# A change to a kernel

A Trainium2 kernel in raw Bass. Each change is traced through the code before it is run; then its result is given, and at the end why.

## The inputs

From the reference program:

~~~python
D_MODEL = 1024
BATCH = 1
SEQ = 256
DEPTH = 2
F32 = jnp.float32
N_EVEN = (DEPTH + 1) // 2
N_ODD = DEPTH // 2
EPS = 1e-6
ROPE_THETA = 500000.0
HG_DIM = 128
HG_WIDTH = D_MODEL // 2
HG_HEADS = HG_WIDTH // HG_DIM
HG_CHUNK = 64
NSA_HD = 64
NSA_WIDTH = D_MODEL // 2
NSA_HEADS = NSA_WIDTH // NSA_HD
NSA_KV = 2
CMP_LEN = 32
CMP_STRIDE = 16
CMP_HIDDEN = 256
SEL_LEN = 64
SEL_TOPN = 8
NSA_WINDOW = 512
NSA_QBLOCK = 64
FORCE_BONUS = 1e4
SWA_HD = 64
SWA_HEADS = D_MODEL // SWA_HD
SWA_KV = 2
SWA_WINDOW = 128
SWA_QBLOCK = 128
N_GROUPS = 4
EXP_PER_GROUP = 8
N_EXPERTS = N_GROUPS * EXP_PER_GROUP
TOP_K = 2
EXPERT_FF = 512
MOE_BLOCK = 256
EV_PROJ = 4 * HG_WIDTH + NSA_WIDTH + 6 * NSA_KV * NSA_HD + 3 * NSA_HEADS
OD_PROJ = SWA_HEADS * SWA_HD + 2 * SWA_KV * SWA_HD
kernel_name = 'hybrid_hgrn2_nsa_swa_hmoe'
~~~

The reference program's inputs, by name, type and shape:

~~~text
x: float32 [1, 256, 1024]
ev_norm: float32 [1, 1024]
ev_w_in: float32 [1, 1024, 3352]
hg_lb_logits: float32 [2, 512]
hg_out_gain: float32 [1, 128]
nsa_q_gain: float32 [1, 64]
nsa_k_gain: float32 [1, 3, 64]
nsa_cmp_pe: float32 [1, 2, 32, 64]
nsa_cmp_w1: float32 [1, 2, 2048, 256]
nsa_cmp_w2: float32 [1, 2, 256, 64]
ev_w_out: float32 [1, 1024, 1024]
od_norm: float32 [1, 1024]
od_w_in: float32 [1, 1024, 1280]
swa_q_gain: float32 [1, 64]
swa_k_gain: float32 [1, 64]
swa_sinks: float32 [1, 16]
od_w_out: float32 [1, 1024, 1024]
moe_norm: float32 [2, 1024]
moe_w_grp: float32 [2, 1024, 4]
moe_b_grp: float32 [2, 4]
moe_w_exp: float32 [2, 1024, 32]
moe_b_exp: float32 [2, 32]
moe_w_gate: float32 [2, 32, 1024, 512]
moe_w_up: float32 [2, 32, 1024, 512]
moe_w_down: float32 [2, 32, 512, 1024]
~~~

## The kernel

This version passes the check below. Parts that the changes do not touch are left out, as marked.

~~~python
from contextlib import ExitStack
import numpy as np
import concourse.bass as bass
from concourse import mybir
P = 128
S = 256
TT = S // P
D = 1024
KD = D // P
EPS = 1e-6
HG_H, HG_D = 4, 128
HGW = HG_H * HG_D
HD = 64
NH, NG = 8, 2
CMP_LEN, CMP_STRIDE, CMP_HID = 32, 16, 256
NCMP = S // CMP_STRIDE - CMP_LEN // CMP_STRIDE + 1
# ... lines 17 to 19 left out
CAP = 32
QE = 4
# ... lines 22 to 39 left out
NEG = -1.0e30
# ... lines 41 to 49 left out
    at, out = 0, {}
# ... lines 51 to 64 left out
def build(nc, weights, small, table, x_in, xT_in, out):
    F, I32, U32 = mybir.dt.float32, mybir.dt.int32, mybir.dt.uint32
    ALU, ACT, AX = mybir.AluOpType, mybir.ActivationFunctionType, mybir.AxisListType
    ctx = ExitStack()
    with ctx:
        def sb(name, shape, dt=F):
            return ctx.enter_context(nc.sbuf_tensor(name, shape, dt))
        def sem(name):
            return ctx.enter_context(nc.semaphore(name))
# ... lines 74 to 78 left out
        probT = sb("probT", [P, 2, 1024])
# ... lines 80 to 87 left out
        hT = side[2][:, 0:2048].rearrange("p (k t) -> p k t", k=KD)
        prob = side[2][:, 2048:4096].rearrange("p (b c) -> p b c", b=2)
        at = 0
        def piece(shape, names, **sizes):
            nonlocal at
            n = int(np.prod(shape))
# ... lines 94 to 100 stand in the diff
        kcT = piece([2, 2, 16], "g j n", g=2, j=2)
        assert at <= CW
        scr = sb("scr", [P, TT * 12 * HD])
        gate = sb("gate", [P, TT, NH, 3])
# ... lines 105 to 109 left out
        PS = ctx.enter_context(nc.psum_tensor("PS", [P, 8, 512], F))
        cat = xn
# ... lines 112 to 117 left out
        decay = prob[:, 0, :]
        mixed = prob[:, 1, :]
        hv = cat[:, :, 0:HGW]
        hgate = hk[:, :, :].rearrange("p h t -> p (h t)").rearrange("p (a n) -> p a n", a=TT)
# ... lines 122 to 128 stand in the diff
        hidden_parts = scr[:, 1280:1536]
        squares = xn[:, 1, 512:1024]
        qT_free = qT[:, NH // 2:, :].rearrange("p a t -> p (a t)")
        vbd = qT_free[:, 0:512].rearrange("p (g h d) -> p g h d", g=2, h=4)
        pcT = qT_free[:, 512:1024].rearrange("p (g a t) -> p g a t", g=2, a=TT)
        flat = heads[:, :, :, :].rearrange("p a h d -> p (a h d)")
        kcd = flat[0:16, 768:1024].rearrange("p (g r d) -> p g r d", g=2, r=2)
        pc = flat[:, 1024:1280].rearrange("p (a h n) -> p a h n", a=TT, h=NH)
# ... lines 137 to 149 left out
        def tb(name, parts=P):
            return TB[0:parts, TABLE[name][0]:TABLE[name][1]]
        ident = tb("id")
        ST, _ = columns([("ssq", 2), ("var", 2), ("rs", 2), ("nt", 8), ("eps", 1), ("lbm", 4), ("lbe", 8),
# ... lines 154 to 158 left out
        def s(name, parts=P):
            return st[0:parts, ST[name][0]:ST[name][1]]
# ... lines 161 to 168 left out
        chunk_done = sem("chunk_done")
        zeroed = sem("zeroed")
# ... lines 171 to 177 left out
        hq_ready, gates_read = sem("hq_ready"), sem("gates_read")
# ... lines 179 to 181 left out
        hv_ready, hgate_ready, hgate_gained = sem("hv_ready"), sem("hgate_ready"), sem("hgate_gained")
# ... lines 183 to 185 left out
        head_sq, head_ssq, head_rs, heads_ready = (sem("head_sq"), sem("head_ssq"), sem("head_rs"),
# ... lines 187 to 189 left out
        blocks_ready, cmp_parts, cmp_hid, cmp_gelu = (sem("blocks_ready"), sem("cmp_parts"), sem("cmp_hid"),
                                                      sem("cmp_gelu"))
# ... lines 192 to 204 stand in the diff
        m_pick, m_pickw_turned, m_pickT = sem("m_pick"), sem("m_pickw_turned"), sem("m_pickT")
        m_gathered, m_gatherT = sem("m_gathered"), sem("m_gatherT")
# ... lines 207 to 213 left out
        units = even_units + odd_units
        U1 = len(even_units)
# ... lines 216 to 221 left out
        G1 = len(even_groups)
        def key_slot(u, h):
            layer, b = units[u][0:2]
            return 2 * b + h // 4 if layer == 0 else h // 8
        def width(u):
            return P if units[u][2] == 0 else S
# ... lines 228 to 235 stand in the diff
            def first_piece(h):
                a, b = h * CW // HG_H, (h + 1) * CW // HG_H
# ... lines 238 to 309 left out
        def _(pool):
            pool.memset(s("eps"), EPS).then_inc(zeroed, 1)
            pool.wait_ge(zeroed, 1)
            pool.memset(scT[:, :, :, :], 0.0).then_inc(zeroed, 1)
            pool.wait_ge(zeroed, 2)
            pool.memset(lrest, 0.0).then_inc(zeroed, 1)
            pool.wait_ge(zeroed, 3)
            pool.memset(kT_lo[64:P, :, :], 0.0).then_inc(zeroed, 1)
# ... lines 318 to 333 stand in the diff
                m = 1 << (lv - 1)
                a = lsum.rearrange("p h (n b m) -> p (h n) b m", b=2, m=m)
                r = lrest.rearrange("p h (n b m) -> p (h n) b m", b=2, m=m)
                nb = HG_H * S // (2 * m)
                pool.wait_ge(decay_ready, lv)
                pool.tensor_tensor(r[:, :, 0, :], r[:, :, 0, :], a[:, :, 1, m - 1:m].broadcast_to([P, nb, m]),
                                   ALU.add).then_inc(pool_step, 1)
                n += 1
                pool.wait_ge(pool_step, n)
                pool.tensor_tensor(a[:, :, 1, :], a[:, :, 1, :], a[:, :, 0, m - 1:m].broadcast_to([P, nb, m]),
                                   ALU.add).then_inc(sums_ready, 1)
                pool.wait_ge(sums_ready, lv)
            for t in range(TT):
                pool.wait_ge(hgate_ready, t + 1)
                pool.tensor_tensor(hgate[:, t, :].rearrange("p (h d) -> p h d", h=HG_H),
                                   hgate[:, t, :].rearrange("p (h d) -> p h d", h=HG_H),
                                   sm("hgg").unsqueeze(1).broadcast_to([P, HG_H, HG_D]),
# ... lines 351 to 360 stand in the diff
                pe.wait_ge(w_landed[even_slot(c)], 16 * (c // NRING + 1))
# ... lines 362 to 384 left out
            def project(w, bank, t, n, ks=range(KD)):
                for k in ks:
                    mm = pe.matmul(PS[:, bank, 0:n], hT[:, k, t * P:(t + 1) * P], w[:, k, 0:n],
                                   start=(k == 0), stop=(k == KD - 1))
                return mm
# ... lines 390 to 420 left out
            def scores(u):
                if u >= 1:
                    pe.wait_ge(masked, u)
                _, _, t, h0, n = units[u]
                for j in range(n):
                    h = h0 + j
                    kT = kT_hi if h % 2 else kT_lo
                    mm = pe.matmul(scores_at(u, j), qT[:, h // 2, t * P:(t + 1) * P],
# ... lines 429 to 435 stand in the diff
                    mm = pe.transpose(PS[:, 2 + c // 4, (c % 4) * P:(c % 4 + 1) * P],
# ... lines 437 to 453 stand in the diff
                pe.wait_ge(heads_ready, q + 1)
                for p_ in range(4):
                    mm = pe.transpose(PS[:, bank, p_ * P:(p_ + 1) * P],
                                      heads[:, t, lo + 2 * p_:lo + 2 * p_ + 2, :].rearrange("p a d -> p (a d)"), ident)
                mm.then_inc(q_turned, 1)
            def turn_keys(layer):
                ks, kb = (4, 2) if layer == 0 else (2, 0)
                pe.wait_ge(heads_ready, TT if layer == 0 else G1 + TT)
                for k in range(ks):
                    for t in range(TT):
                        mm = pe.transpose(PS[:, kb + k // 2, (k % 2) * S + t * P:(k % 2) * S + (t + 1) * P],
                                          kdup[:, t, k, :, :].rearrange("p a d -> p (a d)"), ident)
                mm.then_inc(k_turned, 1)
            def keys_read(layer):
# ... lines 468 to 486 stand in the diff
                return project(w, groups[q][4], groups[q][0], n)
            def project_first():
                w = ring[:, 0, :].rearrange("p (h k n) -> p h k n", h=HG_H, k=KD)
# ... lines 490 to 595 left out
            pe.wait_ge(hv_ready, 2)
# ... lines 597 to 623 stand in the diff
                    o = PS[:, 6 + t, h * P:(h + 1) * P]
                    if t == 1:
# ... lines 626 to 647 stand in the diff
                for k in range(KD):
                    mm = pe.matmul(PS[:, 7 if n else 5, 0:256], hT[:, k, P:2 * P], w[:, k, at:at + 256],
                                   start=(k == 0), stop=(k == KD - 1))
                mm.then_inc(chunk_done if n else quarter_done, 1)
            def turn_last(u, n):
                pe.wait_ge(x_ready, 5 * (u // 2) + 4 + n)
                for k in (4 + 2 * n, 5 + 2 * n):
                    tr = pe.transpose(PS[:, 0 if n else 3, (k % 2) * P:(k % 2 + 1) * P],
                                      x[:, 1, k * P:(k + 1) * P], ident)
                tr.then_inc(last_turned if n else hT_turned, 1)
# ... lines 658 to 751 left out
            end0 = experts(0, 0)
# ... lines 753 to 759 left out
            heads_of(w, G1, 256).then_inc(heads_projected, 1)
            heads_of(w, G1 + 1, 256).then_inc(chunk_done, 1)
            wq0 = cols(odd_landed(1, end0))
            heads_of(wq0, G1 + 2, 512).then_inc(heads_projected, 1)
            wq1 = cols(odd_landed(2, end0))
# ... lines 765 to 805 stand in the diff
        def _(act):
            steps = [0]
            def link(ins):
                steps[0] += 1
                ins.then_inc(act_step, 1)
                act.wait_ge(act_step, steps[0])
            def banks(b, n):
                return PS[:, b:b + n, :].rearrange("p b c -> p (b c)")
            def rsqrt(dst, src, done, scale=1.0, bias=0.0):
                link(act.activation(dst, src, ACT.Ln, bias=bias, scale=scale))
                act.activation(dst, dst, ACT.Exp, scale=-0.5).then_inc(done, 1)
# ... lines 817 to 901 left out
            def evacuate_queries(n, q, bank):
                act.wait_ge(q_turned, n)
                t, lo = groups[q][0:2]
                act.activation(qT[:, lo // 2:lo // 2 + 4, t * P:(t + 1) * P],
                               PS[:, bank, :].rearrange("p (a t) -> p a t", a=4), ACT.Copy).then_inc(q_read, 1)
            def evacuate_keys(layer):
                ks, kb = (4, 2) if layer == 0 else (2, 0)
                act.wait_ge(k_turned, layer + 1)
                act.activation(kT_hi[64:P, 0:ks, :].rearrange("p a t -> p (a t)"),
                               PS[64:P, kb:kb + ks // 2, :].rearrange("p b c -> p (b c)"),
                               ACT.Copy).then_inc(kT_act, 1)
            def exps(u):
                act.wait_ge(shifted, u + 1)
                n, b = units[u][4], u % 2
                w = width(u)
                if units[u][0] == 1:
                    es = s("es")[:, 8 * (u % 4):8 * (u % 4) + n]
# ... lines 919 to 936 stand in the diff
            take_heads(1, chunk_done, 3)
            head_rsqrt(1)
            decays(3)
            act.wait_ge(chunk_done, 4)
            act.activation(hidden_parts, PS[:, 5, 0:S], ACT.Copy).then_inc(gate_parts_ready, 1)
            decays(4)
            act.wait_ge(gates_done, 1)
            act.activation(gate[:, :, :, :].rearrange("p a h b -> p a (h b)"),
                           PS[:, 5, S:S + 64].rearrange("p (a n) -> p a n", a=TT)[:, :, 0:24],
                           ACT.Exp, scale=-1.0).then_inc(gates_read, 1)
# ... lines 947 to 952 left out
            act.preload_act_table(ACT.Gelu_apprx_tanh)
# ... lines 954 to 960 stand in the diff
                for g in range(2):
                    pre = hidden[:, 1, half, g, :].unsqueeze(1).broadcast_to([P, 4, NCMP])
                    ins = act.activation(hcv[:, half, g, :, 0:NCMP], pre, ACT.Gelu_apprx_tanh)
            ins.then_inc(cmp_gelu, 1)
# ... lines 965 to 967 left out
            act.activation(hv[:, 0, :], PS[:, 4, :], ACT.Copy).then_inc(hv_ready, 1)
# ... lines 969 to 974 left out
            act.wait_ge(chunk_done, 8)
            act.activation(hv[:, 1, :], PS[:, 4, :], ACT.Copy).then_inc(hv_ready, 1)
            exps(0)
            act.wait_ge(cmp_shift, 1)
# ... lines 979 to 1011 stand in the diff
                act.wait_ge(x_ready, 5 * layer + 4)
                act.activation(prob[:, 1, 0:768], x[:, 1, 0:768], ACT.Square, accum_out=s("ssqa")).then_inc(ssq_part, 1)
                act.wait_ge(x_ready, 5 * layer + 5)
                act.activation(prob[:, 1, 768:D], x[:, 1, 768:D], ACT.Square,
                               accum_out=s("ssq")[:, 1:2]).then_inc(ssq_ready, 1)
# ... lines 1017 to 1020 left out
                act.activation(xn[:, 1, :], x[:, 1, :], ACT.Copy, scale=s("rs")[:, 1:2]).then_inc(xn_ready, 1)
                act.wait_ge(grp_shift, layer + 1)
                act.activation(s("ge"), s("ge"), ACT.Exp).then_inc(grp_exp, 1)
# ... lines 1024 to 1059 left out
            take_heads(G1 + 2, heads_projected, 4)
            head_rsqrt(G1 + 2)
            take_heads(G1 + 3, heads_projected, 5)
# ... lines 1063 to 1085 stand in the diff
            router(1)
            experts(1, end0)
        @block.vector
        def _(dve):
            steps = [0]
            def link(ins):
                steps[0] += 1
                ins.then_inc(dve_step, 1)
                dve.wait_ge(dve_step, steps[0])
            def tt(o, a, b, op):
                return dve.tensor_tensor(o, a, b, op)
            def last(ap, n):
                return ap.unsqueeze(len(ap.shape)).broadcast_to(list(ap.shape) + [n])
            def mid(ap, n):
                return ap.unsqueeze(1).broadcast_to([ap.shape[0], n, ap.shape[1]])
            def banks(b, n):
                return PS[:, b:b + n, :].rearrange("p b c -> p (b c)")
# ... lines 1103 to 1189 left out
            def head_sums(q):
                n = groups[q][2] - groups[q][1]
                c = 8 * (q % 4)
                dve.wait_ge(head_sq, q + 1)
                link(dve.tensor_reduce(s("hs")[:, c:c + n], squares[:, 0:n * HD].rearrange("p (h d) -> p h d", h=n),
                                       AX.X, ALU.add))
                mean(s("hs")[:, c:c + n], HD, head_ssq)
            def normalise_heads(q):
                t, lo, hi, gains, _ = groups[q]
                n = hi - lo
                dve.wait_ge(head_rs, q + 1)
                h = heads[:, t, lo:hi, :]
                c = 8 * (q % 4)
                refine(s("hr")[:, c:c + n], s("hs")[:, c:c + n], s("nt")[:, 0:n])
                link(tt(h, h, last(s("hr")[:, c:c + n], HD), ALU.mult))
                for a, b, g in gains:
                    ins = tt(heads[:, t, a:b, :], heads[:, t, a:b, :], mid(sm(g), b - a), ALU.mult)
                link(ins)
                tmp = [rots[:, j * 64:j * 64 + n * 8].rearrange("p (h c) -> p h c", h=n) for j in range(4)]
                ins = rope(h, h, mid(tb("cos")[:, t * 8:(t + 1) * 8], n), mid(tb("sin")[:, t * 8:(t + 1) * 8], n),
                           tmp[0:2], tmp[2:4])
                if n < 8:
                    link(ins)
                    for r in range(2):
                        ins = dve.tensor_copy(kdup[:, t, 0:n, r, :], h)
                ins.then_inc(heads_ready, 1)
            def evacuate_keys(layer):
                ks, kb = (4, 2) if layer == 0 else (2, 0)
                dve.wait_ge(k_turned, layer + 1)
                dve.tensor_copy(kT_lo[0:64, 0:ks, :].rearrange("p a t -> p (a t)"),
                                PS[0:64, kb:kb + ks // 2, :].rearrange("p b c -> p (b c)")).then_inc(kT_dve, 1)
# ... lines 1221 to 1223 left out
            normalise_heads(0)
            mix(2)
            take(1)
# ... lines 1227 to 1233 stand in the diff
                    raw = PS[:, 4, (2 * kv + g) * P:(2 * kv + g + 1) * P]
                    half = CMP_STRIDE // 2
                    for hi in range(2):
                        src = raw[:, hi * half:hi * half + NCMP * half].rearrange("p (n l) -> p l n", l=half)
                        ins = tt(blocks[:, kv, hi * half:(hi + 1) * half, g, 0:NCMP], src,
                                 last(pe_[:, kv, hi * half:(hi + 1) * half], NCMP), ALU.add)
            ins.then_inc(blocks_ready, 1)
# ... lines 1241 to 1258 left out
            link(dve.tensor_reduce(s("gs", 16)[:, 0:2], kc_sq, AX.X, ALU.add))
# ... lines 1260 to 1268 left out
            for r in range(2):
                ins = dve.tensor_copy(kcd[:, :, r, :], kcn[:, :, :])
            ins.then_inc(kc_ready, 1)
            evacuate_keys(0)
# ... lines 1273 to 1279 stand in the diff
            def front(u):
                layer, _, t, h0, n = units[u]
                w = width(u)
                b = u % 2
                dve.wait_ge(scored, u + 1)
                if u >= 2:
                    dve.wait_ge(prob_turned, u - 1)
                pr = prob[:, b, :].rearrange("p (h c) -> p h c", h=n)
                mask = tb("causal" if layer == 0 else "window")
                mask = mask[:, P:2 * P] if t == 0 else mask
                rm = s("rmax")[:, 8 * b:8 * b + n]
                sc = banks(0, 2).rearrange("p (h c) -> p h c", h=n)
                for h in range(n):
                    ins = dve.tensor_tensor_reduce(pr[:, h, :], sc[:, h, :], mask, 1.0, 3.0 * NEG, ALU.add, ALU.max,
                                                   rm[:, h:h + 1])
                ins.then_inc(masked, 1)
                dve.wait_ge(masked, u + 1)
                if layer == 1:
                    sk = s("sink8")[:, h0:h0 + n]
# ... lines 1299 to 1325 stand in the diff
            for t in range(TT):
                scores = PS[:, 5, 256 + t * 128:256 + (t + 1) * 128].rearrange("p (h n) -> p h n", h=NH)
                ins = tt(pc[:, t, :, :], scores, mid(tb("cadd")[:, t * 16:(t + 1) * 16], NH), ALU.add)
            link(ins)
# ... lines 1330 to 1379 stand in the diff
                else:
                    n = first_chunk + 1
                    dve.wait_ge(chunk_done, n if iters is None else iters * QC + n)
                xs = x[:, t, half * 512:(half + 1) * 512]
                tt(xs, xs, PS[:, (4 if t else 6) + half, :], ALU.add).then_inc(x_ready, 1)
            def add_quarter(layer, n, first_chunk, iters):
                if n == 0:
                    dve.wait_ge(quarter_done, layer + 1)
                else:
                    c = first_chunk + 2
                    dve.wait_ge(chunk_done, c if iters is None else iters * QC + c)
                xs = x[:, 1, 512 + 256 * n:768 + 256 * n]
                tt(xs, xs, PS[:, 7 if n else 5, 0:256], ALU.add).then_inc(x_ready, 1)
            def evacuate_last(layer, n):
# ... lines 1394 to 1397 left out
                ks = slice(4 + 2 * n, 6 + 2 * n)
# ... lines 1399 to 1410 stand in the diff
                iota = tb("iota").unsqueeze(1).unsqueeze(1).broadcast_to([P, TT, QE, CAP])
                tt(pk, last(rk, CAP), iota, ALU.is_equal).then_inc(m_onehot, 1)
                dve.wait_ge(m_onehot, n)
            def weigh_picks(q, n):
                rk = rank[:, :, bass.ds(QE * q, QE)]
                pk = pick[:, :, :].rearrange("p a (e c) -> p a e c", e=QE)
                tt(pickw[:, :, :].rearrange("p a (e c) -> p a e c", e=QE), pk,
                   last(wexp[:, :, bass.ds(QE * q, QE)], CAP), ALU.mult).then_inc(m_pick, 1)
                dve.tensor_scalar(rk, rk, float(-CAP), None, ALU.add).then_inc(m_lowered, 1)
# ... lines 1420 to 1423 left out
            def choose(layer, t):
# ... lines 1425 to 1441 left out
                link(dve.max_index(at, top, lm))
                link(dve.tensor_scalar(idx, at[:, 0:2], -1.0, 64.0, ALU.mult, ALU.add))
                link(dve.tensor_scalar(o1, rev, idx[:, 0:1], None, ALU.is_equal))
# ... lines 1445 to 1451 stand in the diff
                evacuate_hT(u, 0)
# ... lines 1453 to 1455 left out
                dve.tensor_scalar(s("vara"), s("ssqa"), 1.0 / D, EPS, ALU.mult, ALU.add).then_inc(var_part, 1)
# ... lines 1457 to 1537 left out
            end0 = experts(0, 0)
# ... lines 1539 to 1543 left out
            for q in range(G1, G1 + 3):
# ... lines 1545 to 1572 stand in the diff
    n = w.shape[1]
    w = np.pad(w, ((0, 0), (0, -n % 512)))
    return w.reshape(KD, P, -1, 512).transpose(2, 1, 0, 3).reshape(-1, P, CW)
# ... lines 1576 to 1619 left out
    hgq, hgf, hgi, hgg, nq, kc, vc, ks, vs, kw, vw, gt = [w[:, cut[n]:cut[n + 1]] for n in range(12)]
# ... lines 1621 to 1635 left out
    for layer, base in ((0, MOE0), (1, MOE1)):
# ... lines 1637 to 1654 left out
    for layer in range(2):
# ... lines 1656 to 1669 left out
~~~

## The check

Each version is built for the chip and then run in the instruction-level simulator with its race detector on. The run must end, and the outputs must be finite and agree with the reference within bounds. A version can fail by a data race, a semaphore race, a deadlock, NaN or inf, wrong values, a read of memory that it has not written, or a refusal by the build. The simulator fills memory that was never written with NaN and refuses most reads of bytes that still belong to an earlier tile.

## Change 1, to the kernel above

~~~diff
--- before.py
+++ after.py
@@ -94,7 +94,7 @@
             at += n
             return side[3][:, at - n:at].rearrange("p (%s) -> p %s" % (names, names), **sizes)
         heads = piece([TT, SW_H + SW_G, HD], "a h d", a=TT, h=SW_H + SW_G)
-        v1 = piece([TT, 4, HD + 1], "a k d", a=TT, k=4)
+        v1 = piece([TT, 4, HD], "a k d", a=TT, k=4)
         pc32 = piece([TT, NH, 32], "a h n", a=TT, h=NH)
         hcv = piece([2, 2, 4, 32], "h g r n", h=2, g=2, r=4)
         hck = piece([2, 2, 16], "h g n", h=2, g=2)
@@ -122,7 +122,6 @@
         og = scr[:, 0:1024]
         osq = heads[:, :, :, :].rearrange("p a h d -> p (a h d)")[:, 0:TT * HGW]
         bflat = blocks[:, :, :, :, :].rearrange("p a b c d -> p (a b c d)")
-        weighted = scr[:, 1024:1024 + 8 * HD].rearrange("p (b h c) -> p b h c", b=2, h=4)
         sc01 = bflat[:, 0:HG_H * P].rearrange("p (h t) -> p h t", h=HG_H)
         rots = scr[:, 1024:1280]
         kcn = scr[0:16, 1408:1536].rearrange("p (g d) -> p g d", g=2)
@@ -192,13 +191,13 @@
         cmp_kv, kc_ssq, kc_rs, kc_ready = sem("cmp_kv"), sem("kc_ssq"), sem("kc_rs"), sem("kc_ready")
         kc_turned, kcT_ready, cmp_scored = sem("kc_turned"), sem("kcT_ready"), sem("cmp_scored")
         cmp_shift, cmp_exp, pc_ready, pc_turned = sem("cmp_shift"), sem("cmp_exp"), sem("pc_ready"), sem("pc_turned")
-        pcT_ready, cmp_pv, cmp_out = sem("pcT_ready"), sem("cmp_pv"), sem("cmp_out")
+        pcT_ready, cmp_masked = sem("pcT_ready"), sem("cmp_masked")
         scored, masked, shifted, exped = sem("scored"), sem("masked"), sem("shifted"), sem("exped")
-        prob_turned, probT_ready, pv_done, o_done = (sem("prob_turned"), sem("probT_ready"), sem("pv_done"),
-                                                     sem("o_done"))
+        scaled, prob_turned, probT_ready = sem("scaled"), sem("prob_turned"), sem("probT_ready")
+        pv_done, oT_ready = sem("pv_done"), sem("oT_ready")
         hg_o, hg_sq, hg_ssq, hg_rs, cat_ready = (sem("hg_o"), sem("hg_sq"), sem("hg_ssq"), sem("hg_rs"),
                                                  sem("cat_ready"))
-        cat_turned, catT_ready, out_done = sem("cat_turned"), sem("catT_ready"), sem("out_done")
+        cat_turned, catT_ready, out_done = sem("cat_turned"), [sem(f"catT_ready{t}") for t in range(TT)], sem("out_done")
         routed, grp_shift, grp_exp, e2_shift, e2_exp = (sem("routed"), sem("grp_shift"), sem("grp_exp"),
                                                         sem("e2_shift"), sem("e2_exp"))
         chosen, ranked, route_ready = sem("chosen"), sem("ranked"), sem("route_ready")
@@ -228,8 +227,10 @@
         def scores_at(u, j):
             w = width(u)
             return PS[:, j * w // 512, j * w % 512:j * w % 512 + w]
-        def out_bank(u, j):
-            return 4 + j // 4 if units[u][2] == 0 else 4 + u % 2
+        def out_bank(u):
+            return 4 + (units[u][2] if units[u][0] == 0 else u % 2)
+        def out_chunks(u):
+            return units[u][3] // 2, (units[u][3] + units[u][4]) // 2
         block = ctx.enter_context(nc.Block())
         @block.sync
         def _(sp):
@@ -318,16 +319,14 @@
             pool.wait_ge(zeroed, 4)
             pool.memset(kT_hi[0:64, :, :], 0.0).then_inc(zeroed, 1)
             pool.wait_ge(zeroed, 5)
-            pool.memset(v1[:, :, :, HD:HD + 1], 1.0).then_inc(zeroed, 1)
+            pool.memset(hck[:, :, :, :], 0.0).then_inc(zeroed, 1)
             pool.wait_ge(zeroed, 6)
-            pool.memset(hck[:, :, :, :], 0.0).then_inc(zeroed, 1)
+            pool.memset(hcv[:, :, :, :, :], 0.0).then_inc(zeroed, 1)
             pool.wait_ge(zeroed, 7)
-            pool.memset(hcv[:, :, :, :, :], 0.0).then_inc(zeroed, 1)
+            pool.memset(kcT[:, :, :, :], 0.0).then_inc(zeroed, 1)
             pool.wait_ge(zeroed, 8)
-            pool.memset(kcT[:, :, :, :], 0.0).then_inc(zeroed, 1)
+            pool.memset(pc32[:, :, :, :], 0.0).then_inc(zeroed, 1)
             pool.wait_ge(zeroed, 9)
-            pool.memset(pc32[:, :, :, :], 0.0).then_inc(zeroed, 1)
-            pool.wait_ge(zeroed, 10)
             pool.memset(blocks[:, :, :, :, :], 0.0).then_inc(zeroed, 1)
             n = 0
             for lv in range(1, LEVELS - 1):
@@ -351,10 +350,8 @@
                                    ALU.mult).then_inc(hgate_gained, 1)
             pool.wait_ge(hT_turned, 2 * TT + 1)
             pool.memset(kT_lo[64:P, :, :], 0.0).then_inc(zeroed, 1)
-            pool.wait_ge(zeroed, 12)
+            pool.wait_ge(zeroed, 11)
             pool.memset(kT_hi[0:64, :, :], 0.0).then_inc(zeroed, 1)
-            pool.wait_ge(zeroed, 13)
-            pool.memset(v1[:, :, :, HD:HD + 1], 1.0).then_inc(zeroed, 1)
         @block.tensor
         def _(pe):
             def landed(c):
@@ -429,7 +426,7 @@
                                    kT[:, key_slot(u, h), 0:width(u)], start=True, stop=True)
                 mm.then_inc(scored, 1)
             def turn_probs(u):
-                pe.wait_ge(exped, u + 1)
+                pe.wait_ge(scaled, u + 1)
                 if u >= 1:
                     pe.wait_ge(probT_ready, u)
                 for c in range(8):
@@ -437,17 +434,21 @@
                                       prob[:, u % 2, c * P:(c + 1) * P], ident)
                 mm.then_inc(prob_turned, 1)
             def values(u):
-                _, _, t, h0, n = units[u]
+                layer, _, t, h0, n = units[u]
                 pe.wait_ge(probT_ready, u + 1)
-                before = u - 1 if units[u][2] == 1 and u >= 1 and units[u - 1][2] == 1 else u
-                if before >= 1:
-                    pe.wait_ge(o_done, before)
-                for j in range(n):
-                    o = PS[:, out_bank(u, j), (j % 4) * (HD + 1):(j % 4 + 1) * (HD + 1)]
+                if layer == 1 and u >= U1 + 2:
+                    pe.wait_ge(oT_ready, 3 + u - U1 - 1)
+                elif u == 4:
+                    pe.wait_ge(oT_ready, 2)
+                pT = probT[:, u % 2, :].rearrange("p (j a c) -> p j a c", j=n, a=t + 1)
+                run = 4 if layer == 0 else n
+                for j in range(0, n, run):
+                    at = ((h0 + j) // 2 if layer == 0 else j // 2) * P
                     for a in range(t + 1):
-                        c = j * (t + 1) + a
-                        mm = pe.matmul(o, probT[:, u % 2, c * P:(c + 1) * P], v1[:, a, key_slot(u, h0 + j), :],
-                                       start=(a == 0), stop=(a == t))
+                        for half in range(2):
+                            mm = pe.matmul(PS[half * HD:(half + 1) * HD, out_bank(u), at:at + run // 2 * P],
+                                           v1[:, a, key_slot(u, h0 + j), :], pT[:, j + half:j + run:2, a, :],
+                                           start=(layer == 1 and a == 0), stop=(a == t), skip_group_check=True)
                 mm.then_inc(pv_done, 1)
             def turn_queries(q, bank):
                 t, lo = groups[q][0:2]
@@ -468,19 +469,30 @@
                 pe.wait_ge(kT_dve, layer + 1)
                 pe.wait_ge(kT_act, layer + 1)
                 if layer == 1:
-                    pe.wait_ge(zeroed, 14)
-            def turn_cat(layer, t):
-                pe.wait_ge(cat_ready, TT * layer + t + 1)
-                b = 0 if t else 6
-                for k in range(KD):
-                    tr = pe.transpose(PS[:, b + k // 4, (k % 4) * P:(k % 4 + 1) * P],
-                                      cat[:, t, k * P:(k + 1) * P], ident)
-                tr.then_inc(cat_turned, 1)
+                    pe.wait_ge(zeroed, 12)
+            def turn_cat():
+                pe.wait_ge(cat_ready, 1)
+                for t in range(TT):
+                    for k in range(HG_H):
+                        tr = pe.transpose(PS[:, 6 + t, k * P:(k + 1) * P], cat[:, t, k * P:(k + 1) * P], ident)
+                    tr.then_inc(cat_turned, 1)
+            def catT_complete(layer, t, k):
+                if layer == 0:
+                    if k == 0:
+                        pe.wait_ge(catT_ready[t], 1)
+                    elif k == 4:
+                        pe.wait_ge(oT_ready, 2 if t else 1)
+                    elif k == 6 and t:
+                        pe.wait_ge(oT_ready, 3)
+                elif k % (2 if t else 4) == 0:
+                    pe.wait_ge(oT_ready, 3 + (max(5, 3 + k // 2) if t else 1 + k // 4))
             def out_projection(layer, t, half, c, iters, ks=range(KD)):
                 w = cols(landed(c + half) if layer == 0 else odd_landed(c + half, iters))
-                if half == 0:
-                    pe.wait_ge(catT_ready, 2 * (TT * layer + t + 1))
-                mm = project(w, (4 if t else 6) + half, t, 512, ks)
+                if layer == 0 and half == 1:
+                    pe.wait_ge(catT_ready[1], 1)
+                for k in ks:
+                    catT_complete(layer, t, k)
+                    mm = project(w, (4 if t else 6) + half, t, 512, [k])
                 if KD - 1 in ks:
                     mm.then_inc(chunk_done if t else out_done, 1)
             def heads_of(w, q, n):
@@ -597,27 +609,6 @@
             project(w, 4, 0, 512).then_inc(hgate_done, 1)
             level(8)
             scores(1)
-            project(w, 7, 1, 512).then_inc(chunk_done, 1)
-            turn_probs(0)
-            pe.wait_ge(pc_ready, 1)
-            for g in range(2):
-                for t in range(TT):
-                    mm = pe.transpose(PS[:, 5, (g * TT + t) * P:(g * TT + t + 1) * P],
-                                      pc32[:, t, 4 * g:4 * g + 4, :].rearrange("p h n -> p (h n)"), ident)
-            mm.then_inc(pc_turned, 1)
-            scores(2)
-            pe.wait_ge(pcT_ready, 1)
-            pe.wait_ge(hgate_ready, 1)
-            for t in range(TT):
-                for g in range(2):
-                    mm = pe.matmul(PS[:, 4 + t, g * 256:(g + 1) * 256], pcT[:, g, t, :],
-                                   vbd[:, g, :, :].rearrange("p h d -> p (h d)"), start=True, stop=True)
-            mm.then_inc(cmp_pv, 1)
-            turn_probs(1)
-            scores(3)
-            pe.wait_ge(cmp_out, 1)
-            values(0)
-            pe.wait_ge(hgate_ready, 2)
             pe.wait_ge(lvl_read, LEVELS)
             for t in range(TT):
                 for h in range(HG_H):
@@ -626,22 +617,41 @@
                         pe.matmul(o, sc01[:, h, :], hv[:, 0, h * P:(h + 1) * P], start=True, stop=False)
                     mm = pe.matmul(o, scT[:, h, t, :], hv[:, t, h * P:(h + 1) * P], start=(t == 0), stop=True)
             mm.then_inc(hg_o, 1)
+            project(w, 3, 1, 512).then_inc(chunk_done, 1)
+            pe.wait_ge(pc_ready, 1)
+            for g in range(2):
+                for t in range(TT):
+                    mm = pe.transpose(PS[:, 5, (g * TT + t) * P:(g * TT + t + 1) * P],
+                                      pc32[:, t, 4 * g:4 * g + 4, :].rearrange("p h n -> p (h n)"), ident)
+            mm.then_inc(pc_turned, 1)
+            scores(2)
+            pe.wait_ge(hgate_ready, 2)
+            turn_probs(0)
+            pe.wait_ge(pcT_ready, 1)
+            for t in range(TT):
+                for g in range(2):
+                    for c in range(2):
+                        pe.matmul(PS[:, 4 + t, (2 * g + c) * P:(2 * g + c + 1) * P],
+                                  vbd[:, g, 2 * c:2 * c + 2, :].rearrange("p h d -> p (h d)"), pcT[:, g, t, :],
+                                  start=(g == 0 and c == 0), stop=False, skip_group_check=True)
+            turn_probs(1)
+            scores(3)
+            values(0)
             values(1)
+            turn_cat()
             turn_probs(2)
             scores(4)
             values(2)
             turn_probs(3)
             scores(5)
-            turn_cat(0, 0)
             values(3)
+            out_projection(0, 0, 0, 9, None)
             turn_probs(4)
-            out_projection(0, 0, 0, 9, None)
+            out_projection(0, 0, 1, 9, None, range(KD // 2))
+            values(4)
             turn_probs(5)
-            values(4)
+            out_projection(0, 0, 1, 9, None, range(KD // 2, KD))
             values(5)
-            out_projection(0, 0, 1, 9, None, range(KD // 2))
-            turn_cat(0, 1)
-            out_projection(0, 0, 1, 9, None, range(KD // 2, KD))
             def out_quarter(layer, n, c, iters):
                 w = cols(landed(c + 1) if layer == 0 else odd_landed(c + 1, iters))
                 at = 512 - 256 * (2 - n)
@@ -765,41 +775,41 @@
             heads_of(wq1, G1 + 3, 512).then_inc(heads_projected, 1)
             turn_keys(1)
             turn_queries(G1 + 2, 1)
-            pe.wait_ge(head_sq, G1 + 1)
-            heads_of(wq0, G1 + 4, 512).then_inc(chunk_done, 1)
             pe.wait_ge(q_read, 3)
             keys_read(1)
             scores(U1)
+            pe.wait_ge(head_sq, G1 + 1)
+            heads_of(wq0, G1 + 4, 512).then_inc(chunk_done, 1)
             turn_queries(G1 + 3, 2)
-            pe.wait_ge(head_sq, G1 + 2)
-            heads_of(wq1, G1 + 5, 512).then_inc(chunk_done, 1)
             pe.wait_ge(q_read, 4)
             scores(U1 + 1)
             turn_probs(U1)
+            pe.wait_ge(head_sq, G1 + 2)
+            heads_of(wq1, G1 + 5, 512).then_inc(chunk_done, 1)
             turn_queries(G1 + 4, 6)
             values(U1)
             pe.wait_ge(q_read, 5)
             scores(U1 + 2)
             turn_probs(U1 + 1)
+            scores(U1 + 3)
             values(U1 + 1)
+            out_projection(1, 0, 0, 3, end0, range(KD // 2))
             turn_queries(G1 + 5, 7)
-            scores(U1 + 3)
             turn_probs(U1 + 2)
             pe.wait_ge(q_read, 6)
             scores(U1 + 4)
+            out_projection(1, 0, 0, 3, end0, range(KD // 2, KD))
+            turn_probs(U1 + 3)
             values(U1 + 2)
-            turn_cat(1, 0)
-            turn_probs(U1 + 3)
             scores(U1 + 5)
             values(U1 + 3)
+            out_projection(1, 0, 1, 3, end0, range(KD // 2))
             turn_probs(U1 + 4)
-            out_projection(1, 0, 0, 3, end0)
+            out_projection(1, 0, 1, 3, end0, (4, 5))
+            values(U1 + 4)
             turn_probs(U1 + 5)
-            values(U1 + 4)
+            out_projection(1, 0, 1, 3, end0, (6, 7))
             values(U1 + 5)
-            out_projection(1, 0, 1, 3, end0, range(KD // 2))
-            turn_cat(1, 1)
-            out_projection(1, 0, 1, 3, end0, range(KD // 2, KD))
             router(1, 3, end0)
             experts(1, end0)
         @block.scalar
@@ -919,18 +929,21 @@
                     act.activation(es, es, ACT.Exp, scale=HD ** -0.5)
                 for j in range(n):
                     pr = prob[:, b, j * w:(j + 1) * w]
-                    ins = act.activation(pr, pr, ACT.Exp, bias=s("nm")[:, 8 * b + j:8 * b + j + 1], scale=HD ** -0.5)
+                    c = 8 * b + j
+                    if n == 8:
+                        ins = act.activation(pr, pr, ACT.Exp, bias=s("nm")[:, c:c + 1], scale=HD ** -0.5)
+                    else:
+                        ins = act.activation(pr, pr, ACT.Exp, bias=s("nm")[:, c:c + 1], scale=HD ** -0.5,
+                                             accum_out=s("rc")[:, c:c + 1])
                 ins.then_inc(exped, 1)
             def evacuate_probs(u):
                 act.wait_ge(prob_turned, u + 1)
                 act.activation(probT[:, u % 2, :], banks(2, 2), ACT.Copy).then_inc(probT_ready, 1)
-            def evacuate_cat(layer, t):
-                act.wait_ge(cat_turned, TT * layer + t + 1)
-                act.activation(hT[:, 4:8, t * P:(t + 1) * P],
-                               PS[:, 1 if t else 7, :].rearrange("p (k t) -> p k t", k=4),
-                               ACT.Copy).then_inc(catT_ready, 1)
+            def evacuate_cat():
+                act.wait_ge(cat_turned, 2)
+                act.activation(hT[:, 0:4, P:2 * P], PS[:, 7, :].rearrange("p (k t) -> p k t", k=4),
+                               ACT.Copy).then_inc(catT_ready[1], 1)
             decays(1)
-            act.wait_ge(zeroed, 6)
             take_heads(0, heads_projected, 1)
             head_rsqrt(0)
             decays(2)
@@ -954,7 +967,7 @@
             act.wait_ge(chunk_done, 7)
             act.activation(hidden_parts, PS[:, 5, 0:CMP_HID], ACT.Copy).then_inc(cmp_parts, 1)
             act.wait_ge(cmp_hid, 1)
-            act.wait_ge(zeroed, 8)
+            act.wait_ge(zeroed, 7)
             hidden = PS[:, 5, 0:128].rearrange("p (h k g n) -> p k h g n", k=2, h=2, g=2)[:, :, :, :, 0:NCMP]
             for half in range(2):
                 act.activation(hck[:, half, :, 0:NCMP], hidden[:, 0, half, :, :], ACT.Gelu_apprx_tanh)
@@ -979,33 +992,32 @@
             pcf = pc[:, :, :, :].rearrange("p a h n -> p (a h n)")
             act.activation(pcf, pcf, ACT.Exp, scale=HD ** -0.5).then_inc(cmp_exp, 1)
             exps(1)
+            act.wait_ge(hg_o, 1)
+            act.activation(osq, banks(6, 2), ACT.Square).then_inc(hg_sq, 1)
+            act.wait_ge(hg_ssq, 1)
+            rsqrt(s("gr"), s("gs"), hg_rs)
             act.preload_act_table(ACT.Silu)
             act.wait_ge(hgate_done, 1)
             act.activation(hgate[:, 0, :], PS[:, 4, :], ACT.Silu).then_inc(hgate_ready, 1)
             act.wait_ge(chunk_done, 9)
-            act.activation(hgate[:, 1, :], PS[:, 7, :], ACT.Silu).then_inc(hgate_ready, 1)
+            act.activation(hgate[:, 1, :], PS[:, 3, :], ACT.Silu).then_inc(hgate_ready, 1)
             act.preload_act_table_set(LN_EXP)
-            evacuate_probs(0)
             act.wait_ge(pc_turned, 1)
             act.activation(pcT[:, :, :, :].rearrange("p g a t -> p (g a t)"), PS[:, 5, :],
                            ACT.Copy).then_inc(pcT_ready, 1)
+            evacuate_probs(0)
+            exps(2)
             evacuate_probs(1)
-            exps(2)
             exps(3)
-            act.wait_ge(hg_o, 1)
-            act.activation(osq, banks(6, 2), ACT.Square).then_inc(hg_sq, 1)
+            evacuate_cat()
             evacuate_probs(2)
-            act.wait_ge(hg_ssq, 1)
-            rsqrt(s("gr"), s("gs"), hg_rs)
+            evacuate_probs(3)
             exps(4)
-            evacuate_probs(3)
-            evacuate_cat(0, 0)
             exps(5)
             evacuate_probs(4)
             evacuate_probs(5)
             def router(layer):
                 u = 2 * layer + 1
-                evacuate_cat(layer, 1)
                 norm(u, 0)
                 evacuate_hT(u, 0)
                 evacuate_hT(u, 1)
@@ -1063,23 +1075,22 @@
             evacuate_keys(1)
             evacuate_queries(3, G1 + 2, 1)
             head_rsqrt(G1 + 3)
+            exps(U1)
             take_heads(G1 + 4, chunk_done, took + 2)
+            evacuate_queries(4, G1 + 3, 2)
             head_rsqrt(G1 + 4)
-            evacuate_queries(4, G1 + 3, 2)
-            exps(U1)
+            evacuate_probs(U1)
+            exps(U1 + 1)
             take_heads(G1 + 5, chunk_done, took + 3)
-            evacuate_probs(U1)
             evacuate_queries(5, G1 + 4, 6)
-            exps(U1 + 1)
             head_rsqrt(G1 + 5)
             evacuate_probs(U1 + 1)
             exps(U1 + 2)
             evacuate_queries(6, G1 + 5, 7)
+            exps(U1 + 3)
             evacuate_probs(U1 + 2)
-            exps(U1 + 3)
+            evacuate_probs(U1 + 3)
             exps(U1 + 4)
-            evacuate_cat(1, 0)
-            evacuate_probs(U1 + 3)
             exps(U1 + 5)
             evacuate_probs(U1 + 4)
             evacuate_probs(U1 + 5)
@@ -1227,7 +1238,7 @@
             head_sums(1)
             normalise_heads(1)
             dve.wait_ge(raw_done, 1)
-            dve.wait_ge(zeroed, 11)
+            dve.wait_ge(zeroed, 10)
             pe_ = sm("pe").rearrange("p (k l) -> p k l", k=2)
             for kv in range(2):
                 for g in range(2):
@@ -1273,7 +1284,7 @@
             mix(8)
             take(7)
             dve.wait_ge(kc_turned, 1)
-            dve.wait_ge(zeroed, 9)
+            dve.wait_ge(zeroed, 8)
             dve.tensor_copy(kcT[0:64, :, 0, :], PS[0:64, 5, 0:32].rearrange("p (g n) -> p g n", g=2))
             dve.tensor_copy(kcT[64:P, :, 1, :],
                             PS[64:P, 5, 0:32].rearrange("p (g n) -> p g n", g=2)).then_inc(kcT_ready, 1)
@@ -1299,27 +1310,37 @@
                     link(tt(rm, rm, sk, ALU.max))
                     tt(s("es")[:, 8 * (u % 4):8 * (u % 4) + n], sk, rm, ALU.subtract)
                 dve.tensor_scalar(s("nm")[:, 8 * b:8 * b + n], rm, -HD ** -0.5, None, ALU.mult).then_inc(shifted, 1)
-            def finish(u):
+            def scale(u):
                 layer, br, t, h0, n = units[u]
                 b = u % 2
+                dve.wait_ge(exped, u + 1)
+                rc = s("rc")[:, 8 * b:8 * b + n]
+                pr = prob[:, b, :].rearrange("p (h c) -> p h c", h=n)
+                if n == 8:
+                    link(dve.tensor_reduce(rc, pr, AX.X, ALU.add))
+                if layer == 1:
+                    link(tt(rc, rc, s("es")[:, 8 * (u % 4):8 * (u % 4) + n], ALU.add))
+                link(dve.reciprocal(rc, rc))
+                if layer == 0:
+                    link(tt(rc, rc, gate[:, t, h0:h0 + n, br + 1], ALU.mult))
+                if n == 8:
+                    ins = tt(pr, pr, last(rc, width(u)), ALU.mult)
+                else:
+                    for h in range(n):
+                        ins = dve.tensor_scalar(pr[:, h, :], pr[:, h, :], rc[:, h:h + 1], None, ALU.mult)
+                ins.then_inc(scaled, 1)
+            def take_outputs(u, c0, c1):
+                t = units[u][2]
+                k0 = 4 if units[u][0] == 0 else 0
+                at = 0 if units[u][0] == 0 else c0
                 dve.wait_ge(pv_done, u + 1)
-                nb = n // 4
-                o = PS[:, out_bank(u, 0):out_bank(u, 0) + nb, 0:4 * (HD + 1)].rearrange("p b (h c) -> p b h c", h=4)
-                rc = s("rc")[:, 8 * b:8 * b + n]
-                rc2 = rc.rearrange("p (b h) -> p b h", b=nb)
-                if layer == 1:
-                    es = s("es")[:, 8 * (u % 4):8 * (u % 4) + n].rearrange("p (b h) -> p b h", b=nb)
-                    link(tt(rc2, o[:, :, :, HD], es, ALU.add))
-                    link(dve.reciprocal(rc, rc))
-                    dst = cat[:, t, h0 * HD:(h0 + n) * HD].rearrange("p (b h c) -> p b h c", b=nb, h=4)
-                    tt(dst, o[:, :, :, 0:HD], last(rc2, HD), ALU.mult).then_inc(o_done, 1)
-                else:
-                    link(dve.reciprocal(rc2, o[:, :, :, HD]))
-                    link(tt(rc, rc, gate[:, t, h0:h0 + n, br + 1], ALU.mult))
-                    tt(weighted[:, 0:nb, :, :], o[:, :, :, 0:HD], last(rc2, HD), ALU.mult).then_inc(o_done, 1)
-                    dve.wait_ge(o_done, u + 1)
-                    dst = cat[:, t, HGW + h0 * HD:HGW + (h0 + n) * HD]
-                    link(tt(dst, dst, weighted[:, 0:nb, :, :].rearrange("p b h c -> p (b h c)"), ALU.add))
+                dve.tensor_copy(hT[:, k0 + c0:k0 + c1, t * P:(t + 1) * P],
+                                PS[:, out_bank(u), (c0 - at) * P:(c1 - at) * P].rearrange(
+                                    "p (k t) -> p k t", k=c1 - c0)).then_inc(oT_ready, 1)
+            dve.wait_ge(gates_read, 1)
+            gatef = gate[:, :, :, :].rearrange("p a h b -> p (a h b)")
+            link(dve.tensor_scalar(gatef, gatef, 1.0, None, ALU.add))
+            link(dve.reciprocal(gatef, gatef))
             dve.wait_ge(mixed_ready, LEVELS - 1)
             front(0)
             dve.wait_ge(cmp_scored, 1)
@@ -1330,50 +1351,45 @@
             pch = pc[:, :, :, :].rearrange("p a h n -> p (a h) n")
             link(dve.tensor_reduce(s("cm"), pch, AX.X, ALU.max))
             tt(pch, pch, last(s("cm"), 16), ALU.subtract).then_inc(cmp_shift, 1)
+            scale(0)
+            dve.wait_ge(cmp_exp, 1)
+            dve.wait_ge(zeroed, 9)
+            pcs = pc32[:, :, :, 0:16].rearrange("p a h n -> p (a h) n")
+            for t in range(TT):
+                ins = tt(pc32[:, t, :, 0:16], pc[:, t, :, :], mid(tb("cmul")[:, t * 16:(t + 1) * 16], NH), ALU.mult)
+            ins.then_inc(cmp_masked, 1)
+            dve.wait_ge(cmp_masked, 1)
+            link(dve.tensor_reduce(s("cd"), pcs, AX.X, ALU.add))
+            link(dve.tensor_scalar(s("cd"), s("cd"), 1e-30, None, ALU.max))
+            link(dve.reciprocal(s("cd"), s("cd")))
+            link(tt(s("cd").rearrange("p (a h) -> p a h", a=TT), s("cd").rearrange("p (a h) -> p a h", a=TT),
+                    gate[:, :, :, 0], ALU.mult))
+            tt(pcs, pcs, last(s("cd"), 16), ALU.mult).then_inc(pc_ready, 1)
             take(8)
             front(1)
-            dve.wait_ge(cmp_exp, 1)
-            dve.wait_ge(zeroed, 10)
-            for t in range(TT):
-                ins = tt(pc32[:, t, :, 0:16], pc[:, t, :, :], mid(tb("cmul")[:, t * 16:(t + 1) * 16], NH), ALU.mult)
-            ins.then_inc(pc_ready, 1)
-            dve.wait_ge(pc_ready, 1)
-            link(dve.tensor_reduce(s("cd"), pc32[:, :, :, 0:16].rearrange("p a h n -> p (a h) n"), AX.X, ALU.add))
-            link(dve.tensor_scalar(s("cd"), s("cd"), 1e-30, None, ALU.max))
-            link(dve.reciprocal(s("cd"), s("cd")))
-            dve.wait_ge(gates_read, 1)
-            gatef = gate[:, :, :, :].rearrange("p a h b -> p (a h b)")
-            link(dve.tensor_scalar(gatef, gatef, 1.0, None, ALU.add))
-            link(dve.reciprocal(gatef, gatef))
-            link(tt(s("cd").rearrange("p (a h) -> p a h", a=TT), s("cd").rearrange("p (a h) -> p a h", a=TT),
-                    gate[:, :, :, 0], ALU.mult))
-            front(2)
-            dve.wait_ge(cmp_pv, 1)
-            for t in range(TT):
-                ins = tt(cat[:, t, HGW:D].rearrange("p (h d) -> p h d", h=NH),
-                         PS[:, 4 + t, :].rearrange("p (h d) -> p h d", h=NH), last(s("cd")[:, t * NH:(t + 1) * NH], HD),
-                         ALU.mult)
-            ins.then_inc(cmp_out, 1)
-            dve.wait_ge(cmp_out, 1)
-            finish(0)
-            front(3)
-            finish(1)
             dve.wait_ge(hg_sq, 1)
             link(dve.tensor_reduce(s("gs"), osq.rearrange("p (h d) -> p h d", d=HG_D), AX.X, ALU.add))
             mean(s("gs"), HG_D, hg_ssq)
-            front(4)
+            scale(1)
             dve.wait_ge(hg_rs, 1)
             refine(s("gr"), s("gs"), s("nt"))
             link(tt(og.rearrange("p (h d) -> p h d", d=HG_D), banks(6, 2).rearrange("p (h d) -> p h d", d=HG_D),
                     last(s("gr"), HG_D), ALU.mult))
+            front(2)
             dve.wait_ge(hgate_gained, 2)
             tt(cat[:, :, 0:HGW], og.rearrange("p (a n) -> p a n", a=TT), hgate, ALU.mult).then_inc(cat_ready, 1)
-            finish(2)
+            scale(2)
+            front(3)
+            dve.wait_ge(cat_turned, 1)
+            dve.tensor_copy(hT[:, 0:4, 0:P], PS[:, 6, :].rearrange("p (k t) -> p k t", k=4)).then_inc(catT_ready[0], 1)
+            take_outputs(1, 0, 4)
+            scale(3)
+            front(4)
+            take_outputs(3, 0, 2)
+            scale(4)
             front(5)
-            def evacuate_cat(layer, t):
-                dve.wait_ge(cat_turned, TT * layer + t + 1)
-                dve.tensor_copy(hT[:, 0:4, t * P:(t + 1) * P],
-                                PS[:, 0 if t else 6, :].rearrange("p (k t) -> p k t", k=4)).then_inc(catT_ready, 1)
+            scale(5)
+            take_outputs(5, 2, 4)
             def add_half(layer, t, half, first_chunk, iters):
                 if t == 0:
                     dve.wait_ge(out_done, 2 * layer + half + 1)
@@ -1399,12 +1415,6 @@
                 tt(hT1[:, ks, :], PS[:, 0 if n else 3, 0:2 * P].rearrange("p (k t) -> p k t", k=2),
                    last(sm("g%d" % (2 * layer + 1))[:, ks], P), ALU.mult
                    ).then_inc(last_hT if n else hT_halves[1], 1)
-            evacuate_cat(0, 0)
-            finish(3)
-            finish(4)
-            finish(5)
-            dve.wait_ge(o_done, U1)
-            dve.memset(s("rcp"), 0.0).then_inc(cat_ready, 1)
             def one_hots(q, n):
                 rk = rank[:, :, bass.ds(QE * q, QE)]
                 pk = pick[:, :, :].rearrange("p a (e c) -> p a e c", e=QE)
@@ -1445,7 +1455,6 @@
                 dve.scalar_tensor_tensor(m, rev, idx[:, 1:2], o1, ALU.is_equal, ALU.add).then_inc(chosen, 1)
             def router(layer, first_chunk, iters, build):
                 u = 2 * layer + 1
-                evacuate_cat(layer, 1)
                 for half in range(2):
                     add_half(layer, 0, half, first_chunk, iters)
                 norm(u, 0)
@@ -1545,28 +1554,30 @@
                 head_sums(q)
                 normalise_heads(q)
             evacuate_keys(1)
-            for q in range(G1 + 3, G1 + 5):
-                head_sums(q)
-                normalise_heads(q)
+            head_sums(G1 + 3)
+            normalise_heads(G1 + 3)
             front(U1)
+            scale(U1)
+            head_sums(G1 + 4)
             front(U1 + 1)
-            finish(U1)
+            normalise_heads(G1 + 4)
+            scale(U1 + 1)
+            take_outputs(U1, *out_chunks(U1))
             head_sums(G1 + 5)
+            front(U1 + 2)
             normalise_heads(G1 + 5)
-            front(U1 + 2)
-            finish(U1 + 1)
+            take_outputs(U1 + 1, *out_chunks(U1 + 1))
+            scale(U1 + 2)
             front(U1 + 3)
-            dve.wait_ge(o_done, U1 + 2)
-            dve.memset(s("rcp"), 0.0).then_inc(cat_ready, 1)
+            scale(U1 + 3)
             front(U1 + 4)
-            finish(U1 + 2)
-            evacuate_cat(1, 0)
+            take_outputs(U1 + 2, *out_chunks(U1 + 2))
+            scale(U1 + 4)
             front(U1 + 5)
-            finish(U1 + 3)
-            finish(U1 + 4)
-            finish(U1 + 5)
-            dve.wait_ge(o_done, U1 + 6)
-            dve.memset(s("rcp"), 0.0).then_inc(cat_ready, 1)
+            take_outputs(U1 + 3, *out_chunks(U1 + 3))
+            scale(U1 + 5)
+            take_outputs(U1 + 4, *out_chunks(U1 + 4))
+            take_outputs(U1 + 5, *out_chunks(U1 + 5))
             router(1, DONE_ODD + 3, end0, end0 + 2)
             experts(1, end0)
 def chunked(w):
~~~

### Trace

1. The diff, in order.
   - `v1` shrinks to `[TT,4,HD]` and `weighted` goes.
   - Semaphores: `cmp_pv`, `cmp_out`, `o_done` go. `cmp_masked`, `scaled`, `oT_ready` and a two-entry `catT_ready` come.
   - `out_bank`/`out_chunks` are new. The `zeroed` memsets are renumbered.
   - `values` writes transposed outputs, in banks 4/5.
   - `turn_cat` turns only the HGRN half, into banks 6/7. `out_projection` waits per k.
   - PE, ACT and DVE orders change in both layers. The second hgate half uses bank 3.
   - ACT accumulates row sums into `rc`. DVE `scale` replaces `finish`, and `take_outputs` copies PSUM to `hT`.

2. `zeroed` counts: eps 1, scT 2, lrest 3, kT_lo 4, kT_hi 5, hck 6, hcv 7, kcT 8, pc32 9, blocks 10, then kT_lo 11 and kT_hi 12. Waits: ACT 7 before hck/hcv, DVE 8 for kcT, 9 for pc32, 10 for blocks, Pool 11, PE 12. Each names the right memset. The dropped ACT wait on 6 guarded the ones column, which no longer exists.

3. Unit shapes. t=0 has n=8 and width 128; t=1 has n=4 and width 256. The calls fit layer 0 units 0,1 at t=0, units 2,3 at t=1 heads 0-3, and units 4,5 heads 4-7. `pT` splits 1024 as n·(t+1)·128 = 8·128, the order in which `turn_probs` writes chunks. For run=4 the moving operand is 2·128=256 columns; for layer 1 n=8 it is 512, exactly one bank. Stationary `v1[:,a,slot,:]` is 128×64, and the output starts at partition 0 or 64. Head h lands at chunk h//2, partition (h%2)·64+d, which is the `cat` transpose layout. Legal and correctly placed.

4. Does layer 0 accumulation hold with `start=False` in `values`? The compressed matmuls issue `start=(g == 0 and c == 0)` on bank 4+t over 128 partitions. By the Trainium skill's PSUM page this clears the bits of the whole bank, after which the other three column blocks overwrite and set theirs. All 512 columns are then set in all quadrants, so `values(0)`…`values(5)` add. `vbd[:,g,2c:2c+2,:]` is 128×128, and block 2g+c matches head pair (4g+2c)/2. Layer 1 starts at a=0 once per 64-partition half. Half 1 clears quadrants 2,3 only, so half 0's sum survives.

5. Gates: compressed probabilities are multiplied by `cd`, which already holds 1/sum times gate 0. `scale` multiplies by 1/sum and gate br+1. Each branch is weighted before summation. `gates_read` is waited before `front(0)`, and both gate steps are linked. ACT raises it well before `exps(0)`. In the in-place pc32 path, `cmp_masked` is waited before the reduction.

6. Banks before the compressed sum. Bank 4 held hgate half 0 and bank 3 half 1; `pe.wait_ge(hgate_ready, 2)` precedes `turn_probs(0)` (banks 2,3) and the writes to bank 4. Bank 5 held the turned pc32; `pcT_ready` closes it. Is bank 3 free for `project(w, 3, 1, 512)`? The key evacuation of banks 2,3 has its wait in `keys_read`, and `lvl_read` at LEVELS stands before it; the level code's banks are left out.

7. `hg_o` moves earlier, into banks 6,7. The former bank 7 projection is now in bank 3, so no unread hgate is overwritten. `osq` overlays `kcd` in flat 768:1024, but the compressed-key transposes come earlier on PE, and the PE page states that matmuls complete in program order, so `hg_o` covers them. `cat` overlays `hv`: the write follows `hg_sq`, hence `hg_o`.

8. Layer 0 progress. PE: scores(1), then `lvl_read`, fed by `take(8)`, which follows `pc_ready` and needs only `cmp_exp`. `hg_o` → ACT `hg_sq` → DVE `hg_ssq` after `front(1)` → `hg_rs`. Does `front(2)` block? It needs scored 3 and prob_turned 1. scores(2) needs masked 2 and `pc_ready`, and turn_probs(0) needs hgate_ready 2 and scaled 1; none depends on front(2). `turn_cat` needs cat_ready 1, issued before `scale(2)`, whose input exps(2) follows evacuate_probs(0). Later, front(4) needs scored 5 and prob_turned 3, turn_probs(3) needs scaled 4, and values(3) needs ACT's fourth evacuation, placed before exps(4). front(5) needs prob_turned 4, which is already issued. No cycle.

9. Output reads, layer 0. `take_outputs(1,0,4)` waits pv_done 2, and bank 4 then gets no attention write. `take_outputs(3,0,2)` reads bank 5 with pv_done 4; values(4) writes that bank only after `oT_ready` 2. `take_outputs(5,2,4)` raises it to 3, and the t=1 projection waits for 3 at k=6. Banks 6 and 7 are reused by the output projection after `catT_ready[0]` (k=0) and `catT_ready[1]` (half 1). Overwriting `hT` is safe, as pv_done and cat_turned are raised after the last `hT` projection on in-order PE.

10. `probT` parity: turn_probs(2) follows values(0), turn_probs(3) values(1), turn_probs(4) values(2), turn_probs(5) values(3); the same holds from U1. `rc` parity: exps(u) waits for front(u)'s `shifted`. front(u) itself waits prob_turned u-1, which implies scaled u-1, so scale(u-2) is over before the accumulator overwrites.

11. Layer 1 counts. `oT_ready` becomes 4,5,6,7,8,9 for U1..U1+5. values(U1+2) waits 4, then 5, 6, 7: the previous tenant of each bank. Projection t=0 waits 4 at k=0 and 5 at k=4. For t=1, max(5, 3+k//2)+3 gives 8,8,8,9. Bank 4 needs 8 (U1+4) and chunks 6,7 need 9. Both match.

12. Layer 1 `hT`: could `take_outputs(U1)` overwrite operands of `heads_of(G1+5)`? That projection precedes values(U1) on PE, and pv_done follows both. The heads' bank column is left out. If it is 4/5, values(U1) waits probT_ready raised after ACT's take_heads(G1+4), and values(U1+1) after take_heads(G1+5). Bank 6 is guarded by q_read 5 before out_projection(1,0,0), bank 7 by q_read 6.

13. Layer 1 progress: exps(U1) needs front(U1), which needs q_read 3 only. ACT then takes G1+4, which PE projected after scores(U1). DVE head_sums(G1+4) precedes front(U1+1), so head_rsqrt(G1+4) gets its sum. take_outputs(U1) needs turn_queries(G1+4), fed by normalise_heads(G1+4) just before. head_sums(G1+5) then feeds head_rsqrt(G1+5) ahead of evacuate_probs(U1+1). The tail resolves like layer 0.

14. Router entry: norm may reuse `prob`. `out_done`'s last increment for t=0 comes after turn_probs(5), and in layer 1 `(6, 7)` also follows turn_probs(U1+5), so the last read is complete.

15. Weighing: no fault in the printed lines. The riskiest new access is the accumulation onto the compressed output in banks 4/5, closed by `start=(g == 0 and c == 0)` with `pcT_ready` and hgate_ready 2, and on reuse by `oT_ready` 2. Remaining doubt lies in the left-out level banks and router order. The forecast is a pass.

Verdict before the run: it passes the check (chance of passing: 86 in 100).

### Result

The version passed the check. It also gave the right result on a Trainium2 chip.

## Why change 1 passed

A near version failed with a data race:

~~~text
PsumBankConflict: PSUM bank conflict (core 0): PE WRITE(PS) and the earlier DVE READ(PS) both use PSUM bank 4, partitions 0-31, and nothing orders them: the earlier instruction is DVE instruction #741 and engine PE is only synchronized with DVE instructions through #740.
Prior Instruction I-4953 : DVE TensorCopy wait:S[pv_done]>=11 out=[dt.float32@side2_set+1152:[[4096, 128], [256, 2], [1, 128]]] in=[dt.float32@PS_set+2048:[[4096, 128], [1, 256]]]  update:S[oT_ready]++1
[cut]
~~~

From that version to this one:

~~~diff
--- before.py
+++ after.py
@@ -439,4 +439,6 @@
                 if layer == 1 and u >= U1 + 2:
                     pe.wait_ge(oT_ready, 3 + u - U1 - 1)
+                elif u == 4:
+                    pe.wait_ge(oT_ready, 2)
                 pT = probT[:, u % 2, :].rearrange("p (j a c) -> p j a c", j=n, a=t + 1)
                 run = 4 if layer == 0 else n
@@ -484,5 +486,5 @@
                         pe.wait_ge(oT_ready, 3)
                 elif k % (2 if t else 4) == 0:
-                    pe.wait_ge(oT_ready, 3 + (3 + k // 2 if t else 1 + k // 4))
+                    pe.wait_ge(oT_ready, 3 + (max(5, 3 + k // 2) if t else 1 + k // 4))
             def out_projection(layer, t, half, c, iters, ks=range(KD)):
                 w = cols(landed(c + half) if layer == 0 else odd_landed(c + half, iters))
~~~

The tightest place is layer 1's hand-over of PSUM bank 4. `out_bank` puts `U1 + 4` there, and the t=1 output projection writes the same bank through `(4 if t else 6) + half`. DVE's `take_outputs(U1 + 4, ...)` must finish reading first.

`oT_ready` stands at 3 after layer 0, so that copy raises it to 8. `max(5, 3 + k // 2)` makes the k=0 wait 3+5=8. The waits at k=0, 2, 4, 6 are 8, 8, 8, 9, and 9 also covers `U1 + 5` in bank 5 before half 1.

The near version waited 6, 7, 8, 9. Those counts cover the `hT` chunks each k reads, but not the bank being written. Its message fits: the earlier DVE copy waits `pv_done` 11, hence unit `U1 + 4`, and reads `PS_set+2048`, bank 4. The PE instruction is cut, so the k=0 or k=2 projection matmul is the likely partner.

The deciding rule, from the message and the PSUM page, is that two engines' accesses to one bank and quadrant must be ordered.

The added `elif u == 4` wait orders `values(4)` after the bank 5 copy of unit 3. No printed message shows a failure there.

In layer 0 the sums survive because only the first compressed matmul in each bank has start set.

The trace in hindsight. The forecast was right. Step 11 decided it: its 8, 8, 8, 9 recount correctly, and "Bank 4 needs 8" is the near version's fault. Step 15 ranked the layer 0 accumulation as riskiest; the printed failure lay at step 11's wait.

Step 8, "needs only `cmp_exp`", is false: before `take(8)` DVE also waits `exped` 1 in `scale(0)` and `zeroed` 9. Step 13, "needs q_read 3 only", is false: `scores(U1)` also waits `masked` 6, `kT_dve` 2, `kT_act` 2 and `zeroed` 12. Neither adds a cycle. Step 1 calls `out_bank` new, but the diff redefines an existing function; only `out_chunks` is new. It also credits ACT with the row sums in `rc`, which holds only for units with n=4: for n=8 DVE reduces them in `scale`.

Steps 6, 12 and 14 rested partly on left-out lines: level banks, head banks and router code. The pass settles those doubts for the checker, and the chip run gave right values.

To carry over. When a per-slice wait replaces a whole-tensor wait ahead of an accumulation, check the first count twice: for the slice the matmul reads, and for the last reader of the PSUM bank it writes.
